# A change to a kernel

A Trainium2 kernel in raw Bass. Each change is traced through the code before it is run; then its result is given, and at the end why.

## The inputs

From the reference program:

~~~python
D_MODEL = 1024
BATCH = 1
SEQ = 256
DEPTH = 2
N_MIXERS = 2
N_DIFF_LAYERS = (DEPTH + 1) // 2
N_SWA_LAYERS = DEPTH // 2
DIFF_HEADS = 8
DIFF_HEAD_DIM = D_MODEL // DIFF_HEADS // 2
DIFF_Q_BLOCK = 128
SWA_Q_HEADS = 16
SWA_KV_HEADS = 4
SWA_GROUP = SWA_Q_HEADS // SWA_KV_HEADS
SWA_HEAD_DIM = D_MODEL // SWA_Q_HEADS
WINDOW = 128
SWA_BLOCK = WINDOW
ROPE_DIM = 64
ROPE_THETA = 10000.0
D_FF = 2816
CONV_WIDTH = 3
PLE_DIM = 256
EPS = 1e-6
DEPTH_2 = 1
HEAD_DIM = 64
DIL_GROUPS = ((128, 1), (512, 4), (2048, 16))
DIL_HEADS_PER_GROUP = 4
N_DIL_HEADS = DIL_HEADS_PER_GROUP * len(DIL_GROUPS)
N_SB_HEADS = 8
DIL_WIDTH = N_DIL_HEADS * HEAD_DIM
DIL_OUT_WIDTH = DIL_HEADS_PER_GROUP * HEAD_DIM
SB_WIDTH = N_SB_HEADS * HEAD_DIM
D_FF_2 = 4 * D_MODEL
BLOCK = 128
RMS_EPS = 1e-6
NEG_INF = -1e30
IN_COLS = 3 * DIL_WIDTH + 3 * SB_WIDTH + 2 * D_MODEL
_drawn_inputs = setup_inputs
def setup_inputs(seed=0):
    out = dict(first_inputs(seed))
    for name, value in second_inputs(seed + 1).items():
        if name != "x":
            out[name + "_2"] = value
    return out
def setup_inputs(seed=0):
    import zlib
    import numpy as np
    out = dict(_drawn_inputs(seed))
    spreads = {}
    factors = {'ple_norm': 5.33,
     'swa_sinks': 8.0,
     'ffn_conv_b': 3.091,
     'norm_mix_g_2': 5.211,
     'b_gate_2': 8.0,
     'norm_mlp_g_2': 3.229,
     'norm_final_g_2': 2.871}
    for name, (base, spread) in spreads.items():
        noise = np.random.default_rng([zlib.crc32(name.encode()), seed]).standard_normal(out[name].shape)
        drawn = base * np.exp(spread * noise) if base else spread * noise
        out[name] = __import__('jax').numpy.asarray(drawn.astype(out[name].dtype))
    for name, factor in factors.items():
        out[name] = (out[name] * factor).astype(out[name].dtype)
    return out
~~~

## The kernel

This version passes the check below. Parts that the changes do not touch are left out, as marked.

~~~python
import math
from contextlib import ExitStack
import numpy as np
import concourse.bass as bass
from concourse import mybir
F32 = mybir.dt.float32
F32R = mybir.dt.float32r
BF16 = mybir.dt.bfloat16
I32 = mybir.dt.int32
ALU = mybir.AluOpType
ACT = mybir.ActivationFunctionType
AX = mybir.AxisListType
P = 128
SEQ = 256
T = SEQ // P
D = 1024
KD = D // P
HALF = 512
# ... lines 19 to 21 left out
EPS = 1e-6
UNIT = 2048
RAW = 3
TURN = 12
# ... lines 26 to 32 stand in the diff
SLOPES = [2.0 ** (-8.0 * (n + 1) / N_DIL) for n in range(N_DIL)]
NEG = -1e30
FAR = 1e33
STAGES = [("qkv0", 12), ("pp0", 1), ("wo0", 4), ("ffn0", 33), ("gate0", 4),
# ... lines 37 to 49 left out
V_ATTN = 80
V_MIX = 96
V_COLS = 104
GAIN = {0: V_ATTN, 1: 0, 2: 16, 3: V_ATTN + 8, 4: 8, 5: 24, 6: V_MIX, 7: 40}
V_MIXG = 32
C_ID = 0
# ... lines 56 to 58 left out
C_COLS = C_FREQ + HD // 2
# ... lines 60 to 74 left out
def three_layer_kernel(nc, x, p, positions, attn_norm, ffn_norm, ple_norm, final_norm, diff_w_qkv,
# ... lines 76 to 79 left out
    with ExitStack() as ctx:
        def sb(name, shape, dt=F32):
            return ctx.enter_context(nc.sbuf_tensor(name, shape, dt))
        def sem(name):
            return ctx.enter_context(nc.semaphore(name))
        raw = sb("raw", [P, RAW, UNIT])
        whi = sb("whi", [P, RING, UNIT], F32R)
        wlo = sb("wlo", [P, RING, UNIT], F32R)
# ... lines 88 to 95 left out
        tab = sb("tab", [P, C_COLS])
        vecT = sb("vecT", [P, V_COLS])
        ones = sb("ones", [P, SEQ])
# ... lines 99 to 111 left out
        zerob = sb("zerob", [P, P], BF16)
        scr = sb("scr", [P, 10368])
        ps = ctx.enter_context(nc.psum_tensor("ps", [P, 8, HALF], F32))
        ident = tab[:, C_ID:C_ID + P]
        xhi, xlo = xs[:, :, 0, :], xs[:, :, 1, :]
        def region(first, size, pattern=None, **kw):
# ... lines 118 to 156 left out
        stg = region(8192, 6 * P, "p (a c) -> p a c", a=6)
# ... lines 158 to 180 left out
        ETb = xn.rearrange("p t c -> p (t c)")[:, 0:1536]
        rel = region(0, 1536, "p (b c) -> p b c", b=3)
        rsq = region(1536, 1536, "p (b c) -> p b c", b=3)
        hg = pp
# ... lines 185 to 194 stand in the diff
        tile0_done = sem("tile0_done")
        bank_done = sem("bank_done")
        diag_ready = sem("diag_ready")
        rB_T = sem("rB_T")
        rB_ready = sem("rB_ready")
        r2_ready = sem("r2_ready")
        ones_set = sem("ones_set")
        zeros_set = sem("zeros_set")
        trig_loaded = sem("trig_loaded")
# ... lines 204 to 211 stand in the diff
        table_loaded = sem("table_loaded")
        vecs_loaded = sem("vecs_loaded")
        p_loaded = sem("p_loaded")
        gmid_loaded = sem("gmid_loaded")
# ... lines 216 to 229 left out
        h_ready = sem("h_ready")
        sumsq_ready = sem("sumsq_ready")
        rstd_ready = sem("rstd_ready")
        xT_ready = sem("xT_ready")
        xhi_ready = sem("xhi_ready")
        xlo_ready = sem("xlo_ready")
# ... lines 236 to 283 left out
        quarter_done = sem("quarter_done")
        out_dve = sem("out_dve")
        out_act = sem("out_act")
# ... lines 287 to 292 stand in the diff
            return w[k0 * P:(k0 + kk) * P, c0:c0 + n].rearrange("(k p) n -> p k n", p=P)
        IN2 = []
        u = U0["in2"]
        IN2.append(("vb", 0, u, 2))
        u += 2
        for kind, cols in (("qb", 512), ("kb", 512)):
            for j in range(cols // 256):
# ... lines 300 to 312 left out
        last_use, next_bank, done = {}, 0, 0
# ... lines 314 to 344 left out
        PP_BANK = ((0, 2), (2, 0))
        TB, OB = 4, 5
        S_AT = {"A": 0, "B": 8, "1": 16, "S": 32, "D": 40}
# ... lines 348 to 356 stand in the diff
                    sp.dma_start(lamb[:, :, :], diff_lambda[0].partition_broadcast(P)).then_inc(trig_loaded, 16)
                    sp.dma_start(sinks[:, :], swa_sinks[0].partition_broadcast(P)).then_inc(trig_loaded, 16)
                    sp.dma_start(tab[:, P:C_COLS], table[:, P:C_COLS]).then_inc(table_loaded, 16)
                def load_vectors():
                    for l in range(2):
                        sp.dma_start(pst[:, l], p[l, 0].rearrange("(t q) c -> q t c", q=P)).then_inc(p_loaded, 16)
                    vec_rows = [(ffn_norm, 0, 16), (ple_norm, 16, 16), (norm_mix_g_2, V_MIXG, 8), (norm_mlp_g_2, 40, 8),
                                (b_gate_2, V_BGATE, 16), (diff_subln, V_SUBLN, 1)]
                    for src, r0, n in vec_rows:
                        sp.dma_start(stg[r0:r0 + n, 0, :], src.rearrange("l (r c) -> (l r) c", c=P)).then_inc(vecs_loaded, 16)
                    sp.dma_start(stg[V_MID:V_MID + 8, 0, :], final_norm.rearrange("(r c) -> r c", c=P)).then_inc(vecs_loaded, 16)
                    for l in range(2):
                        sp.dma_start(stg[0:2 * 2 * FT, 1 + 2 * l, :],
                                     ffn_conv_w[l, 0:2].rearrange("t (m c) -> (t m) c", c=P)).then_inc(vecs_loaded, 16)
                        sp.dma_start(stg[0:2 * FT, 2 + 2 * l, :],
                                     ffn_conv_w[l, 2].rearrange("(m c) -> m c", c=P)).then_inc(vecs_loaded, 16)
                        sp.dma_start(stg[2 * FT:4 * FT, 2 + 2 * l, :],
                                     ffn_conv_b[l].rearrange("(m c) -> m c", c=P)).then_inc(vecs_loaded, 16)
                def load(u, src, kk, i=None):
                    if u >= RAW:
                        sp.wait_ge(*unit_split(u - RAW, i))
                    sp.dma_start(raw[:, u % RAW, :].rearrange("p (k n) -> p k n", k=kk), src)\
                        .then_inc(raw_full[u % RAW], 16)
# ... lines 380 to 382 left out
                def load_ffn(l):
# ... lines 384 to 386 left out
                    load(u0, up[:, :, 0:256], KD)
                    load(u0 + 1, up[:, :, FF:FF + 256], KD)
                    with sp.Fori(0, 8 // FFN_TURN) as i:
                        gate_at = [sp.snap(i * (256 * FFN_TURN) + 256 * (1 + n)) for n in range(FFN_TURN)]
                        val_at = [sp.snap(i * (256 * FFN_TURN) + FF + 256 * (1 + n)) for n in range(FFN_TURN)]
                        down_at = [sp.snap(i * FFN_TURN + n) for n in range(FFN_TURN)]
                        for n in range(FFN_TURN):
                            u = u0 + 3 * (1 + n) - 1
                            for what, src in enumerate((up[:, :, bass.ds(gate_at[n], 256)], up[:, :, bass.ds(val_at[n], 256)],
                                                        down[bass.ds(down_at[n], 1)].rearrange("g p k n -> p (g k) n"))):
                                load(u + what, src, (KD, KD, 2)[what], i)
                    for n, it in enumerate((9, 10)):
                        load(u0 + 26 + 2 * n, up[:, :, 256 * it:256 * (it + 1)], KD)
                        load(u0 + 27 + 2 * n, up[:, :, FF + 256 * it:FF + 256 * (it + 1)], KD)
                    for n in range(3):
                        load(u0 + 30 + n, rows(ffn_w_down[l], 2 * (8 + n), 2, 0, D), 2)
# ... lines 403 to 411 stand in the diff
                            load_trig()
                        if u == RAW + 2:
                            load_vectors()
                load(U0["pp0"], rows(ple_w_proj[0], 0, 2, 0, D), 2)
# ... lines 416 to 419 left out
                for c0 in (D, 0, HALF):
                    for j in range(2):
                        load(u, rows(swa_w_qkv[0], 4 * j, 4, c0, HALF), 4)
                        u += 1
                load(U0["pp1"], rows(ple_w_proj[1], 0, 2, 0, D), 2)
# ... lines 425 to 450 left out
                with sp.Fori(0, 12 // MLP_TURN) as i:
                    up_at = [sp.snap(i * (256 * MLP_TURN) + 256 * (2 + n)) for n in range(MLP_TURN)]
                    down_at = [sp.snap(i * MLP_TURN + (1 + n)) for n in range(MLP_TURN)]
                    for n in range(MLP_TURN):
                        u = u0 + 2 * (2 + n) - 1
                        load(u, up[:, :, bass.ds(up_at[n], 256)], KD, i)
# ... lines 457 to 459 left out
                load(u0 + 31, rows(w_mlp_out_2[0], 30, 2, 0, D), 2)
                sp.wait_ge(out_act, 1)
                sp.dma_start(out[0, 0:P, HALF:D], xn[:, 0, HALF:D]).then_inc(stored, 16)
                sp.wait_ge(out_dve, 1)
                sp.dma_start(out[0, 0:P, 0:HALF], xn[:, 0, 0:HALF]).then_inc(stored, 16)
                sp.wait_ge(out_dve, 2)
                sp.dma_start(out[0, P:2 * P, 0:HALF + HALF // 4], xn[:, 1, 0:HALF + HALF // 4]).then_inc(stored, 16)
                sp.wait_ge(stored, 16 * 2 * T)
            @block.gpsimd
            def _(pool):
                steps = [0]
                def settle(ins):
# ... lines 472 to 479 stand in the diff
                        c = 2 * n + t
                        r = rstd[:, c:c + 1]
                        pool.wait_ge(sumsq_ready, c + 1)
# ... lines 483 to 489 stand in the diff
                            pool.wait_ge(rstd_ready, c + 1)
                            pool.tensor_tensor(r2[:, t:t + 1], r, r, ALU.mult).then_inc(r2_ready, 1)
                def o_rstd(st, qt):
# ... lines 493 to 507 left out
                for t in range(T):
# ... lines 509 to 516 left out
                    pool.tensor_scalar(diag[:, t, :], ident, rboth[:, t:t + 1], None, ALU.mult).then_inc(diag_ready, 1)
                for s, (pr, qt) in enumerate(SB_PAIRS):
                    nk = P * (qt + 1)
                    pool.wait_ge(sb_l, s + 1)
                    for buf, fill in ((sbm, 1.0), (sbp, 0.0)):
                        v = buf[:, 0:4 * nk].rearrange("p (j c) -> p j c", j=4)[:, :, nk - P:nk]
                        pool.affine_select(out=v, in_=v, compare_op=ALU.is_gt, fill=fill, base=0,
                                           pattern=[[0, 4], [-1, P]], channel_multiplier=1).then_inc(sb_sel, 1)
# ... lines 525 to 535 left out
            def _(act):
                split = [0]
                tcount = [0]
                def split_hi(u, i=None):
                    act.wait_ge(raw_full[u % RAW], at(16 * (u // RAW + 1), 16 * TURN // RAW, i))
                    if u >= RING:
                        act.wait_ge(weights_used, at(u - RING + 1, TURN, i))
                    act.activation(whi[:, u % RING, :], raw[:, u % RAW, :], ACT.Copy).then_inc(hi_ready, 1)
                half = [0]
                def split_half(count=1):
                    for _ in range(count):
                        u, a = split[0], half[0]
                        cols = slice(a * UNIT // 2, (a + 1) * UNIT // 2)
                        if a == 0:
                            act.wait_ge(raw_full[u % RAW], 16 * (u // RAW + 1))
                            act.wait_ge(weights_used, u - RING + 1)
                        ins = act.activation(whi[:, u % RING, cols], raw[:, u % RAW, cols], ACT.Copy)
                        ins.then_inc(hi_ready if a else hi_half, 1)
                        split[0] += a
                        half[0] = 1 - a
# ... lines 556 to 566 left out
                def copy_T(dst, src, scale=1.0):
                    act.wait_ge(t_ready, tcount[0] + 1)
                    if scale == 1.0:
                        act.activation(dst, src, ACT.Copy).then_inc(t_free, 1)
                    else:
                        act.activation(dst, src, ACT.Copy, scale=scale).then_inc(t_free, 1)
                    tcount[0] += 1
                def tile_done(name, u, t):
                    if t == 0:
                        act.wait_ge(tile0_done, TM[name])
                    else:
                        act.wait_ge(weights_used, u + 1)
                def preload(n, func):
                    act.activation(warm[:, n:n + 1], nhalf[:, 0:1], func)
                def norm_hi(n, t, hf):
                    for b in (2 * hf, 2 * hf + 1):
                        act.wait_ge(xT_ready, KD * n + 4 * t + b + 1)
                        for k in (2 * b, 2 * b + 1):
                            g = GAIN[n] + k
                            act.activation(xhi[:, k, t * P:(t + 1) * P],
                                           ps[:, 4 + b, (k % 2) * SEQ + t * P:(k % 2) * SEQ + (t + 1) * P],
# ... lines 588 to 594 stand in the diff
                    act.activation(xn[:, t, :], h[:, t, :], ACT.Square, accum_out=ss[:, c:c + 1]).then_inc(sumsq_ready, 1)
                def boundary(n):
                    norm_hi(n, 0, 0)
                    norm_hi(n, 0, 1)
                    norm_sumsq(n, 0)
                    norm_hi(n, 1, 0)
                    norm_hi(n, 1, 1)
                    norm_sumsq(n, 1)
                def rms_row(n):
                    act.wait_ge(rB_T, n + 1)
                    act.activation(rB[:, :], ps[:, (0, 0, 7)[n], 0:SEQ], ACT.Copy).then_inc(rB_ready, 1)
                    if n == 2:
                        act.activation(rBq[:, :], ps[:, 7, 0:SEQ], ACT.Copy, scale=0.125).then_inc(rB_ready, 1)
                def ple_proj(l, hf):
                    u = U0[f"pp{l}"]
                    if hf == 0:
                        act.wait_ge(tile0_done, TM[f"pp{l}"])
                    else:
                        act.wait_ge(weights_used, u + 1)
# ... lines 614 to 616 left out
                def res_done(name, u, t, hf):
                    if 2 * t + hf < 3:
                        act.wait_ge(bank_done, 3 * RES_ORDER.index(name) + 2 * t + hf + 1)
                    else:
                        act.wait_ge(weights_used, u + 1)
                def gate(l, after):
                    n = 3 + 3 * l
                    def bank(t, hf):
# ... lines 625 to 627 left out
                        act.activation(xn[:, t, hf * HALF:(hf + 1) * HALF], ps[:, 2 * t + hf, :], ACT.Sigmoid,
                                       scale=rstd[:, c:c + 1]).then_inc(gate_ready, 1)
# ... lines 630 to 641 left out
                def ffn(l):
# ... lines 643 to 650 left out
                    def low(gv, used):
                        act.wait_ge(weights_used, used)
                        act.activation(ulow[:, gv, :].rearrange("p (j c) -> p j c", j=2),
                                       ps[:, 4 + 2 * gv:6 + 2 * gv, SEQ:2 * SEQ], ACT.Copy).then_inc(low_read[l], 1)
# ... lines 655 to 657 left out
                    def hidden_hi(buf, wait):
                        act.wait_ge(hid_ready[l], wait)
                        act.activation(ohi[:, 2 * buf:2 * buf + 2, :].rearrange("p a c -> p (a c)"), hid[:, buf, :],
                                       ACT.Copy).then_inc(hhi_ready[l], 1)
                    def iteration(it, i=None, ug=None, after=None):
# ... lines 663 to 671 left out
                        else:
                            act.wait_ge(weights_used, after)
# ... lines 674 to 692 left out
                def block_exp(b):
                    a = b % 2
                    act.wait_ge(max_ready, b - a + 2)
                    for j in range(2):
                        ins = act.activation(Eb[:, a, j, :], ps[:, 6 + j, a * SEQ:(a + 1) * SEQ], ACT.Exp,
                                             bias=nmax[:, b, j:j + 1], scale=1.0, accum_out=esum[:, b, j:j + 1])
                    ins.then_inc(exp_ready, 1)
                def o_copy0(st, s):
                    qt, i = BLOCKS[s]
                    b = 8 * st + s
                    act.wait_ge(o_ready, b + 1)
                    c = (4 * st + i) * P
                    act.activation(junk, ps[:, OB, 0:P], ACT.Square, scale=rsum[:, b, 0:1],
# ... lines 706 to 730 stand in the diff
                norm_sumsq(0, 1)
                ahead(0)
                act.wait_ge(trig_arg, 1)
                act.activation(trg[:, 0, :], trg[:, 0, :], ACT.Sin).then_inc(trig_ready, 1)
# ... lines 735 to 763 left out
                def o_hi(first, nt, count, qt, scaled):
# ... lines 765 to 767 left out
                    if scaled:
                        act.activation(dst, src, ACT.Identity, scale=subg).then_inc(ohi_ready, 1)
                    else:
                        act.activation(dst, src, ACT.Copy).then_inc(ohi_ready, 1)
# ... lines 772 to 849 left out
                def swa_hi(s):
# ... lines 851 to 853 left out
                    act.activation(ohi[:, m:m + 3:2, qt * P:(qt + 1) * P], ps[:, OB, 0:2 * P].rearrange("p (a c) -> p a c", c=P),
                                   ACT.Copy).then_inc(swa_hi_ready, 1)
# ... lines 856 to 908 left out
                def sb_hi(s):
                    pr, qt = SB_PAIRS[s]
                    act.wait_ge(o_ready, S_AT["S"] + 2 * s + 2)
                    act.activation(ohi[:, pr:pr + 2, qt * P:(qt + 1) * P], ps[:, OB, 0:2 * P].rearrange("p (a c) -> p a c", c=P),
                                   ACT.Copy).then_inc(sb_hi_ready, 1)
# ... lines 914 to 925 left out
                def dil_hi(s):
                    pr, qt = DIL_PAIRS[s]
                    act.wait_ge(o_ready, S_AT["D"] + s + 1)
                    act.activation(ohi[:, 4 + pr, qt * P:(qt + 1) * P], ps[:, OB, 0:P], ACT.Copy).then_inc(dil_hi_ready, 1)
# ... lines 930 to 992 left out
                def relu_hi(it, i=None):
                    b = it % 3
                    act.wait_ge(weights_used, at(u0 + 2 * it if it else u0 + 1, TURN, i))
                    bank = 4 + 2 * (it % 2)
                    act.activation(rel[:, b, :].rearrange("p (j c) -> p j c", j=2), ps[:, bank:bank + 2, SEQ:2 * SEQ],
                                   ACT.Copy).then_inc(rlow_read, 1)
# ... lines 999 to 1013 left out
                def last_squares(t, c0, c1, n, parts):
                    act.wait_ge(h_ready, 4 * 7 + parts)
                    act.activation(xn[:, t, c0:c1], h[:, t, c0:c1], ACT.Square, accum_out=ssl[:, n:n + 1]).then_inc(sumsq_ready, 1)
                def last_half(t, c0, gains):
                    act.wait_ge(rstd_ready, 17 + t)
                    act.wait_ge(gained, gains)
                    act.activation(xn[:, t, c0:D], pp[:, t, c0:D], ACT.Copy, scale=rstd[:, 16 + t:17 + t]).then_inc(out_act, 1)
# ... lines 1021 to 1031 left out
            def _(dve):
                split = [0]
# ... lines 1034 to 1038 left out
                def split_lo(u, i=None):
                    dve.wait_ge(hi_ready, at(u + 1, TURN, i))
                    dve.tensor_tensor(wlo[:, u % RING, :], raw[:, u % RAW, :], whi[:, u % RING, :].bitcast(F32),
                                      ALU.subtract).then_inc(lo_ready, 1)
                half, halved = [0], [0]
                def split_half(count=1):
                    for _ in range(count):
                        u, a = split[0], half[0]
# ... lines 1047 to 1054 stand in the diff
                        ins = dve.tensor_tensor(wlo[:, u % RING, cols], raw[:, u % RAW, cols], whi[:, u % RING, cols].bitcast(F32),
# ... lines 1056 to 1063 stand in the diff
                    if half[0]:
                        split_half()
                    while split[0] < min(u + RING, NU):
                        split_lo(split[0])
                        split[0] += 1
# ... lines 1069 to 1073 left out
                def tile_done(name, u, t):
                    if t == 0:
                        dve.wait_ge(tile0_done, TM[name])
                    else:
                        dve.wait_ge(weights_used, u + 1)
                def res_done(name, u, t, hf):
                    if 2 * t + hf < 3:
                        dve.wait_ge(bank_done, 3 * RES_ORDER.index(name) + 2 * t + hf + 1)
                    else:
                        dve.wait_ge(weights_used, u + 1)
                def residual(name, u, t, hf):
                    res_done(name, u, t, hf)
                    v = h[:, t, hf * HALF:(hf + 1) * HALF]
                    dve.tensor_tensor(v, ps[:, 2 * t + hf, :], v, ALU.add).then_inc(h_ready, 1)
                def norm_lo(n, t, hf):
                    for b in (2 * hf, 2 * hf + 1):
                        dve.wait_ge(xhi_ready, 2 * KD * n + KD * t + 2 * b + 2)
                        for k in (2 * b, 2 * b + 1):
                            g = GAIN[n] + k
                            c = (k % 2) * SEQ + t * P
                            dve.scalar_tensor_tensor(xlo[:, k, t * P:(t + 1) * P], ps[:, 4 + b, c:c + P], vecT[:, g:g + 1],
                                                     xhi[:, k, t * P:(t + 1) * P].bitcast(F32), ALU.mult, ALU.subtract)\
                                .then_inc(xlo_ready, 1)
# ... lines 1097 to 1168 left out
                def gate(l, t, hf):
                    cols = slice(hf * HALF, (hf + 1) * HALF)
# ... lines 1171 to 1173 left out
                    dve.tensor_tensor(xn[:, t, cols], xn[:, t, cols], pp[:, t, cols], ALU.mult).then_inc(prod_ready, 1)
                    dve.wait_ge(prod_ready, n)
                    dve.tensor_tensor(h[:, t, cols], h[:, t, cols], xn[:, t, cols], ALU.add).then_inc(h_ready, 1)
                def ffn(l):
# ... lines 1178 to 1209 left out
                    def hidden_lo(buf, n):
                        dve.wait_ge(hhi_ready[l], n)
                        dve.tensor_tensor(olo[:, 2 * buf:2 * buf + 2, :].rearrange("p a c -> p (a c)"), hid[:, buf, :],
                                          ohi[:, 2 * buf:2 * buf + 2, :].rearrange("p a c -> p (a c)").bitcast(F32),
                                          ALU.subtract).then_inc(hlo_ready[l], 1)
# ... lines 1215 to 1255 left out
                def o_lo(first, nt, count, qt, scaled):
                    dve.wait_ge(ohi_ready, count + 1)
                    src = ps[:, TB, 0:nt * P].rearrange("p (a c) -> p a c", c=P)
                    dst = olo[:, first:first + nt, qt * P:(qt + 1) * P]
                    hi = ohi[:, first:first + nt, qt * P:(qt + 1) * P].bitcast(F32)
                    if scaled:
                        dve.scalar_tensor_tensor(dst, src, subg, hi, ALU.mult, ALU.subtract).then_inc(olo_ready, 1)
                    else:
# ... lines 1264 to 1280 stand in the diff
                both = trg[:, 0, :].rearrange("p (a t f) -> p a t f", a=2, t=T)
                dve.wait_ge(table_loaded, 16)
                dve.wait_ge(trig_loaded, 16 * 3)
                settle(dve.tensor_copy(posf, posi[:, :]))
                for t in range(T):
                    ins = dve.tensor_scalar(ang[:, t, :], tab[:, C_FREQ:C_FREQ + HD // 2], posf[:, t:t + 1], None, ALU.mult)
# ... lines 1287 to 1290 left out
                for a in range(2):
# ... lines 1292 to 1294 left out
                    settle(dve.tensor_scalar(turns[:, 0:HD], turns[:, 0:HD], MAGIC, None, ALU.subtract))
# ... lines 1296 to 1339 left out
                dve.tensor_scalar(subg, vecT[:, V_SUBLN:V_SUBLN + 1], 1.0 - LAM_INIT, None, ALU.mult).then_inc(vecs_ready, 1)
# ... lines 1341 to 1420 left out
                def swa_lo(s):
# ... lines 1422 to 1424 left out
                    dve.tensor_tensor(olo[:, m:m + 3:2, qt * P:(qt + 1) * P], ps[:, OB, 0:2 * P].rearrange("p (a c) -> p a c", c=P),
                                      ohi[:, m:m + 3:2, qt * P:(qt + 1) * P].bitcast(F32), ALU.subtract).then_inc(o_read, 2)
# ... lines 1427 to 1467 left out
                for t in range(T):
                    dve.wait_ge(h_ready, 22 + 2 * t)
# ... lines 1470 to 1477 left out
                def in2_evac(n):
# ... lines 1479 to 1489 left out
                    dve.wait_ge(weights_used, u + 1)
# ... lines 1491 to 1506 left out
                def sb_lo(s):
                    pr, qt = SB_PAIRS[s]
                    cols = slice(qt * P, (qt + 1) * P)
                    dve.wait_ge(sb_hi_ready, s + 1)
                    dve.tensor_tensor(olo[:, pr:pr + 2, cols], ps[:, OB, 0:2 * P].rearrange("p (a c) -> p a c", c=P),
                                      ohi[:, pr:pr + 2, cols].bitcast(F32), ALU.subtract).then_inc(o_read, 2)
# ... lines 1513 to 1534 left out
                def dil_lo(s):
                    pr, qt = DIL_PAIRS[s]
                    cols = slice(qt * P, (qt + 1) * P)
# ... lines 1538 to 1575 left out
                for j in range(4):
                    if j % 2 == 0:
                        dve.wait_ge(weights_used, U0["sbup"] + j // 2 + 1)
                    dve.wait_ge(gates_ready, j + 1)
                    dve.tensor_tensor(mB[:, j, :], ps[:, j, :], gb[:, 2 * j:2 * j + 2, :].rearrange("p a c -> p (a c)"), ALU.mult)
                def merge_lo(j):
                    dve.wait_ge(mhi_ready, j + 1)
                    dve.tensor_tensor(xlo[:, 2 * j:2 * j + 2, :], mB[:, j, :].rearrange("p (a c) -> p a c", c=SEQ),
                                      xhi[:, 2 * j:2 * j + 2, :].bitcast(F32),
                                      ALU.subtract).then_inc(mlo_ready, 1)
                for j in range(4):
                    if j < 3:
                        dve.wait_ge(dilup_done, j + 1)
                    else:
                        dve.wait_ge(weights_used, U0["dilup"] + 1)
# ... lines 1591 to 1606 left out
                def square_lo(it, i=None):
# ... lines 1608 to 1617 left out
                    dve.tensor_tensor(olo[:, 2 * b:2 * b + 2, :].rearrange("p a c -> p (a c)"), rsq[:, b, :],
                                      ohi[:, 2 * b:2 * b + 2, :].rearrange("p a c -> p (a c)").bitcast(F32),
                                      ALU.subtract).then_inc(rlo_ready, 1)
# ... lines 1621 to 1634 left out
                def last_residual(t, bank, c0, c1):
                    v = h[:, t, c0:c1]
                    dve.scalar_tensor_tensor(v, ps[:, bank, 0:c1 - c0], r2[:, t:t + 1], v, ALU.mult, ALU.add).then_inc(h_ready, 1)
                def last_gain(t, c0, c1, parts):
                    dve.wait_ge(h_ready, 4 * 7 + parts)
# ... lines 1640 to 1662 left out
            def _(pe):
                tuse = [0]
                def mm(o, l, r, start, stop):
                    return pe.matmul(o, l, r, start=start, stop=stop, skip_group_check=True)
                def slot(ring, u, kk):
                    return ring[:, u % RING, :].rearrange("p (k n) -> p k n", k=kk)
                def tm_half(u, t, hi, lo, kk, bank, start, stop, xwait=None, i=None, k0=0, wait=None):
# ... lines 1670 to 1672 left out
                    wh, wl = slot(whi, u, kk), slot(wlo, u, kk)
# ... lines 1674 to 1677 left out
                    for k in range(kk):
                        if xwait is not None:
                            pe.wait_ge(xlo_ready, xwait + KD * t + k + 1)
# ... lines 1681 to 1688 left out
                    if t == 1:
                        ins.then_inc(weights_used, 1)
                    elif stop:
                        ins.then_inc(tile0_done, 1)
                def fm_half(u, m, hi, lo, kk, bank, xwait=None, i=None, k0=0, last=1, signal=None, part=None):
                    wh, wl = slot(whi, u, kk), slot(wlo, u, kk)
# ... lines 1695 to 1697 left out
                    for k in range(kk) if part is None else part:
                        if xwait is not None and m == 0:
                            pe.wait_ge(xlo_ready, xwait + KD + max(k + 1, 2))
# ... lines 1701 to 1703 left out
                    if m == last and k == kk - 1:
                        ins.then_inc(weights_used, 1)
                    elif signal is not None:
                        ins.then_inc(signal, 1)
                def up_high(u, m, bank, part, start, xwait=None):
                    wh = slot(whi, u, KD)
                    for k in part:
                        if xwait is not None:
                            pe.wait_ge(xlo_ready, xwait + KD + max(k + 1, 2))
# ... lines 1713 to 1715 left out
                def up_low(u, m, bank, start):
                    wl = slot(wlo, u, KD)
# ... lines 1718 to 1720 left out
                def up_unit(u, bank, low_first, i=None, between=None):
# ... lines 1722 to 1729 left out
                    else:
                        for m in range(2):
                            up_high(u, m, bank, range(KD), True)
                        for m in range(2):
                            ins = up_low(u, m, bank, False)
                    ins.then_inc(weights_used, 1)
                def row_piece(u, t, b, hi, lo, kk, bank, c0, w, start, stop, k0=0, signal=None, by=1):
                    wh, wl = slot(whi, u, kk), slot(wlo, u, kk)
                    if t + b == 0:
                        pe.wait_ge(*unit_split(u))
                    for k in range(kk):
                        xh = hi[:, k0 + k, t * P:(t + 1) * P]
                        xl = lo[:, k0 + k, t * P:(t + 1) * P]
                        mm(ps[:, bank, 0:w], xh, wh[:, k, c0:c0 + w], start and k == 0, False)
                        mm(ps[:, bank, 0:w], xh, wl[:, k, c0:c0 + w], False, False)
                        ins = mm(ps[:, bank, 0:w], xl, wh[:, k, c0:c0 + w], False, stop and k == kk - 1)
# ... lines 1746 to 1755 stand in the diff
                        for k in (2 * b, 2 * b + 1):
                            c = (k % 2) * SEQ + t * P
                            ins = pe.transpose(ps[:, 4 + b, c:c + P], h[:, t, k * P:(k + 1) * P], ident)
                        ins.then_inc(xT_ready, 1)
                BY_BANK = [(j, t, b) for t in range(T) for b in range(2) for j in range(2)]
                def last_rows(u, hi, lo, k0s, n, places, order=BY_BANK, before=()):
                    for i, (j, t, b) in enumerate(order):
# ... lines 1763 to 1765 left out
                        row_piece(u + j, t, b, hi, lo, 2, 2 * t + b, b * HALF, HALF, False, j == 1, k0s[j],
                                  None if j == 0 else weights_used if t and b else bank_done, 2 if t and b else 1)
                        if i in places:
                            norm_T(n, *divmod(places.index(i), 2))
# ... lines 1770 to 1785 left out
                def qk_T(c, name, t, srcs):
                    t_begin(f"{name}{t}")
                    pe.wait_ge(rope_ready, 2 * c + t + 1)
                    for n, src in enumerate(srcs):
                        ins = pe.transpose(ps[:, TB, n * P:(n + 1) * P], src, ident)
                    ins.then_inc(t_ready, 1)
                def flat_tiles(t, n):
                    return [rotA[:, t, i * P:(i + 1) * P] for i in range(n)]
                def keep_busy(n):
                    for _ in range(n):
# ... lines 1796 to 1806 stand in the diff
                    tm_half(base + 2 * c + j, t, xhi, xlo, 4, (0, 2, 6)[c] + t, j == 0, j == 1,
                            None if xwait is None else xwait + 4 * j, k0=4 * j)
                def chunk_piece(u, j, t, a, bank):
                    done = None
# ... lines 1811 to 1853 stand in the diff
                for t in range(T):
                    chunk_half(u, 2, 0, t)
                    qk_T(0, "0q0", t, flat_tiles(t, 4))
                pe.wait_ge(p_loaded, 32)
                pe.wait_ge(rope_read, 2)
                for b in range(2):
                    for k in range(2):
                        for t in range(T):
                            ins = pe.transpose(ps[:, b, k * SEQ + t * P:k * SEQ + (t + 1) * P],
                                               pst[:, b, t, k * P:(k + 1) * P], ident)
                    ins.then_inc(pT_ready, 1)
                pe.wait_ge(vecs_loaded, 16 * 13)
                pe.transpose(ps[:, 5, 0:V_ROWS], stg[0:V_ROWS, 0, :], ident[0:V_ROWS, 0:V_ROWS])
                n = 4 * FT
                for a in range(4):
                    ins = pe.transpose(ps[:, 5, 80 + a * n:80 + (a + 1) * n], stg[0:n, 1 + a, :], ident[0:n, 0:n])
# ... lines 1870 to 1958 left out
                def first_ups(u, n, between=None):
# ... lines 1960 to 1966 left out
                    up_low(u, 1, 4, False).then_inc(weights_used, 1)
# ... lines 1968 to 2031 left out
                def gate(l):
# ... lines 2033 to 2038 left out
                    last_rows(U0[f"gate{l}"] + 2, xhi, xlo, (4, 6), n + 1, (5, 6), before=((0, lambda: pe.wait_ge(xlo_ready, 2 * KD * (n + 1))),))
# ... lines 2040 to 2275 left out
                last_rows(U0["wout"] + 2, xhi, xlo, (4, 6), 7, (2, 4, 6), before=((0, lambda: pe.wait_ge(mlo_ready, 4)),))
# ... lines 2277 to 2303 left out
def kernel(**inputs):
# ... lines 2305 to 2312 left out
    table = constants()
# ... lines 2314 to 2319 left out
~~~

## The check

Each version is built for the chip and then run in the instruction-level simulator with its race detector on. The run must end, and the outputs must be finite and agree with the reference within bounds. A version can fail by a data race, a semaphore race, a deadlock, NaN or inf, wrong values, a read of memory that it has not written, or a refusal by the build. The simulator fills memory that was never written with NaN and refuses most reads of bytes that still belong to an earlier tile.

## Change 1, to the kernel above

~~~diff
--- before.py
+++ after.py
@@ -26,7 +26,7 @@
 FFN_TURN = TURN // 3
 MLP_TURN = TURN // 2
 RING = 4
-WARM0 = 40
+WARM0 = 30
 LAM_INIT = 0.8 - 0.6 * math.exp(0.0)
 DIL_GROUPS = ((128, 1), (512, 4), (2048, 16))
 N_DIL = 12
@@ -185,10 +185,11 @@
         gfin = region(6144, D)
         gmid = region(6144, D)
         raw_full = [sem(f"raw_full{s}") for s in range(RAW)]
-        first_half = sem("first_half")
+        first_rows = [sem(f"first_rows{n}") for n in range(4)]
         first_lo = sem("first_lo")
         hi_ready = sem("hi_ready")
         first_cast = sem("first_cast")
+        rows_cast = sem("rows_cast")
         hi_half = sem("hi_half")
         lo_ready = sem("lo_ready")
         weights_used = sem("weights_used")
@@ -204,8 +205,8 @@
         gates_ready = sem("gates_ready")
         dilup_done = sem("dilup_done")
         prod_ready = sem("prod_ready")
-        h_loaded = [sem(f"h_loaded{t}") for t in range(T)]
-        ident_loaded = sem("ident_loaded")
+        h_loaded = [sem(f"h_loaded{b}") for b in range(4)]
+        ident_set = sem("ident_set")
         gain0_loaded = sem("gain0_loaded")
         gain0_T = sem("gain0_T")
         gain0_ready = sem("gain0_ready")
@@ -287,6 +288,9 @@
         stored = sem("stored")
         def column(m, i):
             return slice(m, m + 1) if i is None else bass.ds(i * (2 * FFN_TURN) + m, 1)
+        x_blocks = [(h[:, :, b * SEQ:(b + 1) * SEQ], x[0, :, b * SEQ:(b + 1) * SEQ].rearrange("(t q) c -> q t c", q=P)) for b in range(4)]
+        def first_piece(ring, u, k, n):
+            return ring[:, u, k * HALF:(k + n) * HALF]
         def unit_split(u, i=None):
             return lo_ready, at(u + 1, TURN, i)
         def rows(w, k0, kk, c0, n):
@@ -348,9 +352,20 @@
         with nc.Block() as block:
             @block.sync
             def _(sp):
-                sp.dma_start(h[:, 0, :], x[0, 0:P, :]).then_inc(h_loaded[0], 16)
-                sp.dma_start(stg[0:16, 5, :], attn_norm.rearrange("l (r c) -> (l r) c", c=P)).then_inc(gain0_loaded, 16)
                 wq = diff_w_qkv[0]
+                def load_x(b):
+                    sp.dma_start(*x_blocks[b]).then_inc(h_loaded[b], 16)
+                def load_first(u, k, n, done):
+                    sp.dma_start(first_piece(raw, u, k, n).rearrange("p (k n) -> p k n", n=HALF),
+                                 rows(wq, 4 * u + k, n, 0, HALF)).then_inc(done, 16)
+                load_x(0)
+                load_first(0, 1, 1, first_rows[1])
+                load_x(1)
+                load_first(0, 3, 1, raw_full[0])
+                load_x(2)
+                load_first(1, 0, 2, first_rows[3])
+                load_x(3)
+                load_first(1, 2, 2, raw_full[1])
                 def load_trig():
                     sp.dma_start(posi[:, :], positions[0].rearrange("(t p) -> p t", p=P),
                                  allow_slow_non_contiguous=True).then_inc(trig_loaded, 16)
@@ -403,9 +418,7 @@
                 u = U0["qkv0"]
                 for c0 in (0, D, 2 * D, HALF, D + HALF, 2 * D + HALF):
                     for j in range(2):
-                        if u == 1:
-                            sp.wait_ge(first_half, 16)
-                        if u:
+                        if u > 1:
                             load(u, rows(wq, 4 * j, 4, c0, HALF), 4)
                         u += 1
                         if u == RAW:
@@ -472,8 +485,11 @@
                     steps[0] += 1
                     ins.then_inc(pool_step, 1)
                     pool.wait_ge(pool_step, steps[0])
+                pool.memset(zerob[:, :], 0.0).then_inc(zeros_set, 1)
                 pool.memset(ones[:, :], 1.0).then_inc(ones_set, 1)
-                pool.memset(zerob[:, :], 0.0).then_inc(zeros_set, 1)
+                pool.wait_ge(ones_set, 1)
+                pool.affine_select(out=ident, in_=ones[:, 0:P], compare_op=ALU.is_equal, fill=0.0, base=0,
+                                   pattern=[[-1, P]], channel_multiplier=1).then_inc(ident_set, 1)
                 settle(pool.memset(nhalf, -0.5))
                 def norm_rstd(n):
                     for t in range(T):
@@ -483,7 +499,7 @@
                         settle(pool.tensor_scalar(r, ss[:, c:c + 1], 1.0 / D, EPS, ALU.mult, ALU.add))
                         pool.tensor_tensor(r, r, nhalf[:, 0:1], ALU.pow).then_inc(rstd_ready, 1)
                         if n in (1, 4):
-                            pool.wait_ge(ident_loaded, 16)
+                            pool.wait_ge(ident_set, 1)
                             pool.wait_ge(rstd_ready, c + 1)
                             pool.tensor_scalar(diag[:, t, :], ident, r, None, ALU.mult).then_inc(diag_ready, 1)
                         if n == 7:
@@ -588,7 +604,8 @@
                                            ACT.Identity, scale=vecT[:, g:g + 1]).then_inc(xhi_ready, 1)
                 def norm_sumsq(n, t):
                     if n == 0:
-                        act.wait_ge(h_loaded[t], 16)
+                        for b in range(4):
+                            act.wait_ge(h_loaded[b], 16)
                     else:
                         act.wait_ge(h_ready, 4 * (n - 1) + 2 * t + 2)
                     c = 2 * n + t
@@ -706,25 +723,30 @@
                                    accum_out=oss[:, st, qt, i:i + 1])
                     act.activation(xn[:, qt, c:c + P], ps[:, OB, 0:P], ACT.Identity, scale=rsum[:, b, 0:1])\
                         .then_inc(o_read, 1)
-                first = raw[:, 0, :].rearrange("p (k n) -> p k n", k=4)
-                act.dma_start(tab[:, 0:P], table[:, 0:P]).then_inc(ident_loaded, 16)
-                act.dma_start(first[:, 0:2], rows(diff_w_qkv[0], 0, 2, 0, HALF)).then_inc(first_half, 16)
-                act.dma_start(first[:, 2:4], rows(diff_w_qkv[0], 2, 2, 0, HALF)).then_inc(raw_full[0], 16)
-                act.dma_start(h[:, 1, :], x[0, P:2 * P, :]).then_inc(h_loaded[1], 16)
+                act.dma_start(stg[0:16, 5, :], attn_norm.rearrange("l (r c) -> (l r) c", c=P)).then_inc(gain0_loaded, 16)
+                for k in (0, 2):
+                    act.dma_start(first_piece(raw, 0, k, 1), diff_w_qkv[0][k * P:(k + 1) * P, 0:HALF]).then_inc(first_rows[k], 16)
                 act.wait_ge(ones_set, 1)
                 act.activation(warm[:, 6:7], ones[:, 0:1], ACT.Identity)
-                def first_hi(u, a, done):
-                    cols = slice(a * UNIT // 2, (a + 1) * UNIT // 2)
-                    act.wait_ge(raw_full[u], 16)
-                    act.activation(whi[:, u, cols], raw[:, u, cols], ACT.Copy).then_inc(done, 1)
+                def first_xhi(b):
+                    for k in (2 * b, 2 * b + 1):
+                        act.wait_ge(xT_ready, k + 1)
+                        g = GAIN[0] + k
+                        act.activation(xhi[:, k, :], ps[:, 4 + b, (k % 2) * SEQ:(k % 2 + 1) * SEQ], ACT.Identity,
+                                       scale=vecT[:, g:g + 1]).then_inc(xhi_ready, 2)
+                def first_hi(u, k, n, loaded, done):
+                    act.wait_ge(loaded, 16)
+                    act.activation(first_piece(whi, u, k, n), first_piece(raw, u, k, n), ACT.Copy).then_inc(done, 1)
                 act.wait_ge(gain0_ready, 1)
-                norm_hi(0, 0, 0)
-                first_hi(0, 1, hi_ready)
-                norm_hi(0, 0, 1)
-                norm_hi(0, 1, 0)
-                first_hi(1, 0, hi_half)
-                norm_hi(0, 1, 1)
-                first_hi(1, 1, hi_ready)
+                first_xhi(0)
+                first_hi(0, 1, 1, first_rows[1], rows_cast)
+                first_hi(0, 2, 1, first_rows[2], rows_cast)
+                first_xhi(1)
+                first_hi(0, 3, 1, raw_full[0], hi_ready)
+                first_xhi(2)
+                first_hi(1, 0, 2, first_rows[3], rows_cast)
+                first_xhi(3)
+                first_hi(1, 2, 2, raw_full[1], hi_ready)
                 split[0] = 2
                 ahead(-1)
                 norm_sumsq(0, 0)
@@ -1047,8 +1069,6 @@
                         cols = slice(a * UNIT // 2, (a + 1) * UNIT // 2)
                         if a:
                             dve.wait_ge(hi_ready, u + 1)
-                        elif u == 0:
-                            dve.wait_ge(first_cast, 1)
                         else:
                             halved[0] += 1
                             dve.wait_ge(hi_half, halved[0])
@@ -1056,8 +1076,6 @@
                                                 ALU.subtract)
                         if a:
                             ins.then_inc(lo_ready, 1)
-                        elif u < 2:
-                            ins.then_inc(first_lo, 1)
                         split[0] += a
                         half[0] = 1 - a
                 def ahead(u):
@@ -1264,17 +1282,30 @@
                         dve.tensor_tensor(dst, src, hi, ALU.subtract).then_inc(olo_ready, 1)
                 dve.wait_ge(gain0_T, 1)
                 dve.tensor_copy(vecT[:, V_ATTN:V_ATTN + 16], ps[:, 0, 0:16]).then_inc(gain0_ready, 1)
-                dve.wait_ge(first_half, 16)
-                dve.tensor_copy(whi[:, 0, 0:UNIT // 2], raw[:, 0, 0:UNIT // 2]).then_inc(first_cast, 1)
-                split_half()
+                def first_xlo(b):
+                    for k in (2 * b, 2 * b + 1):
+                        dve.wait_ge(xhi_ready, 2 * k + 2)
+                        g = GAIN[0] + k
+                        dve.scalar_tensor_tensor(xlo[:, k, :], ps[:, 4 + b, (k % 2) * SEQ:(k % 2 + 1) * SEQ], vecT[:, g:g + 1],
+                                                 xhi[:, k, :].bitcast(F32), ALU.mult, ALU.subtract).then_inc(xlo_ready, 2)
+                def first_low(u, k, n, cast, done):
+                    dve.wait_ge(*cast)
+                    dve.tensor_tensor(first_piece(wlo, u, k, n), first_piece(raw, u, k, n), first_piece(whi, u, k, n).bitcast(F32),
+                                      ALU.subtract).then_inc(done, 1)
+                dve.wait_ge(first_rows[0], 16)
+                dve.tensor_copy(first_piece(whi, 0, 0, 1), first_piece(raw, 0, 0, 1)).then_inc(first_cast, 1)
+                first_low(0, 0, 1, (first_cast, 1), first_lo)
                 dve.wait_ge(gain0_ready, 1)
-                norm_lo(0, 0, 0)
-                split_half()
-                norm_lo(0, 0, 1)
-                norm_lo(0, 1, 0)
-                split_half()
-                norm_lo(0, 1, 1)
-                split_half()
+                first_xlo(0)
+                first_low(0, 1, 1, (rows_cast, 1), first_lo)
+                first_xlo(1)
+                dve.wait_ge(rows_cast, 2)
+                first_low(0, 2, 2, (hi_ready, 1), lo_ready)
+                first_xlo(2)
+                first_low(1, 0, 2, (rows_cast, 3), first_lo)
+                first_xlo(3)
+                first_low(1, 2, 2, (hi_ready, 2), lo_ready)
+                split[0] = 2
                 ahead(-1)
                 ang = trg[:, 1, 0:2 * HD // 2].rearrange("p (t f) -> p t f", t=T)
                 turns = trg[:, 2, :]
@@ -1746,10 +1777,7 @@
                     if signal is not None:
                         ins.then_inc(signal, by)
                 def norm_T(n, t, hf):
-                    if n == 0:
-                        pe.wait_ge(h_loaded[t], 16)
-                    else:
-                        pe.wait_ge(h_ready, 4 * (n - 1) + 2 * t + hf + 1)
+                    pe.wait_ge(h_ready, 4 * (n - 1) + 2 * t + hf + 1)
                     for b in (2 * hf, 2 * hf + 1):
                         if t:
                             pe.wait_ge(xlo_ready, 2 * KD * n + 2 * b + 2)
@@ -1796,11 +1824,17 @@
                         mm(ps[:, 3, 0:P], zerob[:, :], zerob[:, :], True, True)
                 pe.wait_ge(zeros_set, 1)
                 keep_busy(WARM0)
-                pe.wait_ge(ident_loaded, 16)
+                pe.wait_ge(ident_set, 1)
                 pe.wait_ge(gain0_loaded, 16)
                 pe.transpose(ps[:, 0, 0:16], stg[0:16, 5, :], ident[0:16, 0:16]).then_inc(gain0_T, 1)
-                for hf in range(2):
-                    norm_T(0, 0, hf)
+                def first_T(b):
+                    pe.wait_ge(h_loaded[b], 16)
+                    for k in (2 * b, 2 * b + 1):
+                        for t in range(T):
+                            c = (k % 2) * SEQ + t * P
+                            ins = pe.transpose(ps[:, 4 + b, c:c + P], h[:, t, k * P:(k + 1) * P], ident)
+                        ins.then_inc(xT_ready, 1)
+                first_T(0)
                 pe.wait_ge(gain0_ready, 1)
                 u = U0["qkv0"]
                 def chunk_half(base, c, j, t, xwait=None):
@@ -1811,43 +1845,55 @@
                     if a:
                         done = weights_used if t else tile0_done if j else None
                     wh, wl = slot(whi, u, 4), slot(wlo, u, 4)
-                    if u == 0:
-                        ks = (2 * a, 2 * a + 1)
-                        high = lambda k: xhi[:, k, t * P:(t + 1) * P]
-                        pe.wait_ge(*((hi_ready, 1) if a else (first_cast, 1)))
-                        for k in ks:
-                            pe.wait_ge(xhi_ready, KD * t + k + 1)
-                            mm(ps[:, bank + t, :], high(k), wh[:, k, :], k == 0, False)
-                        pe.wait_ge(*((lo_ready, 1) if a else (first_lo, 1)))
-                        for k in ks:
-                            mm(ps[:, bank + t, :], high(k), wl[:, k, :], False, False)
-                        for k in ks:
-                            pe.wait_ge(xlo_ready, KD * t + k + 1)
-                            ins = mm(ps[:, bank + t, :], xlo[:, k, t * P:(t + 1) * P], wh[:, k, :], False, False)
-                        if t and a:
-                            ins.then_inc(weights_used, 1)
-                        return
-                    if u == 1 and t + a == 0:
-                        pe.wait_ge(first_lo, u + 1)
-                    elif t + a == 0 or u < 2 and t == 0:
+                    if t + a == 0:
                         pe.wait_ge(*unit_split(u))
                     for k in (2 * a, 2 * a + 1):
-                        if u < 2:
-                            pe.wait_ge(xlo_ready, KD * t + 4 * j + k + 1)
                         xh, xl = xhi[:, 4 * j + k, t * P:(t + 1) * P], xlo[:, 4 * j + k, t * P:(t + 1) * P]
                         mm(ps[:, bank + t, :], xh, wh[:, k, :], j + k == 0, False)
                         mm(ps[:, bank + t, :], xh, wl[:, k, :], False, False)
                         ins = mm(ps[:, bank + t, :], xl, wh[:, k, :], False, j == 1 and k == 3)
                     if done is not None:
                         ins.then_inc(done, 1)
-                for a in range(2):
-                    chunk_piece(0, 0, 0, a, 0)
-                    norm_T(0, 1, a)
-                for a in range(2):
-                    chunk_piece(0, 0, 1, a, 0)
-                for t in range(T):
-                    for a in range(2):
-                        chunk_piece(1, 1, t, a, 0)
+                def first_mm(x_, w_, k, t, start=False, stop=False):
+                    return mm(ps[:, t, :], x_[:, k, t * P:(t + 1) * P], first_piece(w_, k // 4, k % 4, 1), start, stop)
+                def high_high(ks, cast):
+                    for k, w in zip(ks, cast):
+                        pe.wait_ge(*w)
+                        pe.wait_ge(xhi_ready, 2 * k + 2)
+                        for t in range(T):
+                            first_mm(xhi, whi, k, t, k == 0)
+                def low_high(ks):
+                    for k in ks:
+                        pe.wait_ge(xlo_ready, 2 * k + 2)
+                        for t in range(T):
+                            first_mm(xlo, whi, k, t)
+                def high_low(ks, low):
+                    pe.wait_ge(*low)
+                    for t in range(T):
+                        for k in ks:
+                            ins = first_mm(xhi, wlo, k, t, False, k == 7)
+                        if t == 0 and k == 7:
+                            ins.then_inc(tile0_done, 1)
+                    if k in (3, 7):
+                        ins.then_inc(weights_used, 1)
+                high_high((0,), ((first_cast, 1),))
+                high_low((0,), (first_lo, 1))
+                high_high((1,), ((rows_cast, 1),))
+                low_high((0,))
+                first_T(1)
+                low_high((1,))
+                high_low((1,), (first_lo, 2))
+                high_high((2, 3), ((rows_cast, 2), (hi_ready, 1)))
+                low_high((2, 3))
+                first_T(2)
+                high_low((2, 3), (lo_ready, 1))
+                high_high((4, 5), ((rows_cast, 3), (rows_cast, 3)))
+                low_high((4, 5))
+                first_T(3)
+                high_low((4, 5), (first_lo, 3))
+                high_high((6, 7), ((hi_ready, 2), (hi_ready, 2)))
+                low_high((6, 7))
+                high_low((6, 7), (lo_ready, 2))
                 for j in range(2):
                     for t in range(T):
                         chunk_half(u, 1, j, t)
~~~

### Trace

1. Hunks in order.
 - `WARM0` 40 to 30: fewer dummy matmuls into bank 3.
 - Semaphores: `first_half` becomes `first_rows[0..3]`; `rows_cast` added; `h_loaded` has four entries, by column block; `ident_loaded` becomes `ident_set`.
 - `x_blocks` and `first_piece` helpers added.
 - SP: x in four column blocks of both row tiles, interleaved with pieces of raw units 0 and 1; the load loop starts at u = 2.
 - Pool: zerob first, then ones, then `affine_select` builds `ident` on chip.
 - `norm_rstd` waits `ident_set`; `norm_sumsq(0)` waits all four `h_loaded`.
 - ACT: gain and rows 0, 2 loaded on its queue; `first_xhi`, `first_hi`.
 - DVE: `first_xlo`, `first_low`, `split[0] = 2`.
 - PE: `first_T`, `first_mm`, three product groups, banks 0, 1 and 4 to 7; `chunk_piece` simplified.

2. Loads. `x_blocks[b]` pairs `h[:, :, 256b:256b+256]`, shape [128, 2, 256], with x rearranged to q t c, [128, 2, 256]. `load_first(0,1,1)` writes k = 1 of unit 0 from rows 128 to 255; `(0,3,1)` goes to `raw_full[0]`; `(1,0,2)` uses `rows(wq, 4, 2, ...)`, matching k = 4, 5; `(1,2,2)` starts at 6. ACT loads k = 0, 2 as [128, 512] into `first_piece(raw, 0, k, 1)`, [128, 512]. All eight k rows have one writer. Each of `first_rows[0..3]` receives 16 once. `raw_full[0]` and `raw_full[1]` get 16 each, as a unit's single count, so later waits at `16 * (u // RAW + 1)` keep their totals.

3. Does a later reuse of raw slot 0 assume `raw_full[0]` covers all of unit 0? `load(3)` waits `unit_split(0)`, lo_ready at 1. That increment is `first_low(0, 2, 2, (hi_ready, 1), lo_ready)`. It follows reads of rows 0 and 1 in DVE order, but `first_lo` reads of raw rows 0, 1 precede on the same in-order engine. The ACT reads of rows 1, 2, 3 precede `hi_ready` 1 in ACT order. Semaphore updates are engine-attached on completion and both queues are strict FIFO, so earlier reads are finished. Unit 1 likewise: `lo_ready` 2 follows `first_lo` 3. The old code ordered halves the same way, with `first_lo` ahead of `lo_ready`.

4. Identity. `tab[:, 0:128]` was loaded by ACT; now Pool writes it. Pool memsets ones, waits `ones_set` 1, then `affine_select` with `is_equal`, channel_multiplier 1, pattern [[-1, 128]]: value p - c; keep in_ where p - c = 0, else 0.0. That yields identity. The later `affine_select` uses the same keep-where-true form with `is_gt`. SP's table load covers only `P:C_COLS`, so bytes are disjoint. Who reads `ident`? Among the printed readers, PE waits `ident_set`; Pool's `diag` waits it for n 1 and 4; other readers on PE follow in order. Pool line `tensor_scalar(diag[:, t, :], ident, rboth...)` is same-engine, much later and after its own settle waits. No remaining printed line names `ident_loaded`; a left-out one cannot be seen.

5. Gain load moved to the ACT queue: `stg[0:16, 5, :]`, same `gain0_loaded`, waited by PE. `load_vectors` writes `stg` slots 0 to 4 only. `gain0_T` writes bank 0 columns 0 to 15 on PE; DVE copies bank 0 to `vecT` and raises `gain0_ready`; PE waits `gain0_ready` 1 before bank 0 matmuls. Between them `first_T(0)` writes bank 4 only. Closed.

6. Transposes. `first_T(b)` fills bank 4 + b: k = 2b at columns 0 to 255, k = 2b+1 at 256 to 511. The increment sits in the `for t` or the `for k` body? `ins.then_inc(xT_ready, 1)` is indented with `for t`, inside `for k`, so two increments per b, eight total. `first_xhi` waits `xT_ready` k + 1. For b = 0, k = 0 ACT waits 1 and then reads bank 4 columns 0 to 255. PE at that moment may be transposing k = 1 into bank 4, columns 256 to 511. Question: is the PE write of bank 4 ordered with the ACT read?

7. `xT_ready` 1 comes on completion of the second transpose of k = 0. PE then issues transposes for k = 1 into `ps[:, 4, 256:384]` and `384:512` with no wait. ACT's k = 0 activation needs `xT_ready` 1, `gain0_ready` 1. For b = 0 `gain0_ready` arrives after `gain0_T` plus a DVE copy, which nothing orders after k = 1's transposes. For b = 1, `first_T(1)` follows `low_high((0,))`; ACT waits `xT_ready` 3 in `first_xhi(1)` and may then start while k = 3's transposes write bank 5. The Trainium skill's PSUM page says two engines on the same bank and quadrant at once raise `PSUM_COLLISION`, disjoint columns included. Nothing orders them. The previous `norm_T` placed its increment differently: `for k` loop, then `ins.then_inc(xT_ready, 1)` outside the k loop, one per bank per t, so ACT read bank 4 + b only after both k were transposed, and for t = 1 PE waited `xlo_ready` before writing that bank again. That care is missing in `first_T`.

8. Counts of `xT_ready`: `norm_hi` waits `KD * n + 4 * t + b + 1`; boundary 0 had 2 × 4 = 8 increments, now 8. Indentation check of `first_T`: `for k` at one level, `for t` deeper, `c` and `ins` deeper, and `ins.then_inc` at the level of `for t`. The reading in step 7 stands, and `first_xhi` waiting on k + 1 up to 8 agrees with it.

9. ACT and DVE on the same bank: `first_xlo(0)` k = 0 waits `xhi_ready` 2, given by ACT's k = 0. DVE then reads bank 4 while ACT reads k = 1 from bank 4. Disjoint columns, same bank and quadrants, and read against read is also named a collision. The prior `norm_lo` waited `2*b + 2`, the whole bank's pair, before reading. So a second unordered pair exists: ACT k = 1 against DVE k = 0, in every b.

10. Remaining places. `xhi_ready` totals 16, as 2 × KD; `xlo_ready` 16. Accumulation: bank 0 and 1 each start at k = 0 with `start`; all later products have start False; `k == 7` stops. `weights_used`: raised at (2, 3) and (6, 7), total 2; `tile0_done` once. `high_low((0,))` waits `first_lo` 1, sequences 2 and 3 match DVE order. `rows_cast` reaches 1, 2, 3 in ACT order. DVE's unit 0 rows 2, 3 wait `rows_cast` 2 and `hi_ready` 1. `high_high` (0) needs `xhi_ready` 2 from ACT, which needs only `first_T(0)` and `gain0_ready`: no cycle. `first_T(1)` waits only loads. Banks 4 to 7 are not shared with banks 0 and 1.

11. Values would come out right in ordering of data, since each column range is waited for. The fault ranked first is the bank sharing: DVE reads bank 4 for k = 0 directly after `xhi_ready` 2 while ACT starts k = 1 on the same bank as soon as `xT_ready` 2 holds, normally already true. With PE writing k odd while ACT reads k even, the same exposure repeats. The forecast is a PSUM bank conflict, reported as a data race; the residual doubt is whether the check flags disjoint columns of one bank.

Verdict before the run: it fails with a data race (chance of passing: 22 in 100).

### Result

The version failed with a data race.

~~~text
PsumBankConflict: PSUM bank conflict (core 0): Activation READ(ps) and the earlier PE WRITE(ps) both use PSUM bank 4, partitions 0-31, and nothing orders them: the earlier instruction is PE instruction #35 and engine Activation is only synchronized with PE instructions through #33.
Prior Instruction I-5119 :  PE Matmult out=[dt.float32@ps_set+2432:[[4096, 128], [1, 128]]] in=[dt.float32@tab_set:[[1184, 128], [1, 128]], dt.float32@h_set+1152:[[2048, 128], [1, 128]]] start_tensor_calc=True stop_tensor_calc=True is_transpose=True tile_size=(128, 128) tile_position=(0, 0)  update:S[xT_ready]++1
Current Instruction I-794 : ACT Activation out=[dt.float32r@xs_set:[[4096, 128], [1, 256]]] in=[dt.float32@ps_set+2048:[[4096, 128], [1, 256]], 0, dt.float32@vecT_set+80:[[104, 128], [1, 1]], 0] func=ActivationFunctionType.Identity  update:S[xhi_ready]+=2
~~~

## Trying a fix

Step 7 found this: I-794 is `first_xhi(0)`'s k = 0 read of bank 4; I-5119 at 2432 is the k = 1, t = 1 transpose, PE #35, beyond #33. ACT must wait for both k. Step 9's DVE read needs the same cure, since both ACT reads must precede it.

~~~diff
--- before.py
+++ after.py
@@ -731,5 +731,5 @@
                 def first_xhi(b):
                     for k in (2 * b, 2 * b + 1):
-                        act.wait_ge(xT_ready, k + 1)
+                        act.wait_ge(xT_ready, 2 * b + 2)
                         g = GAIN[0] + k
                         act.activation(xhi[:, k, :], ps[:, 4 + b, (k % 2) * SEQ:(k % 2 + 1) * SEQ], ACT.Identity,
@@ -1285,5 +1285,5 @@
                 def first_xlo(b):
                     for k in (2 * b, 2 * b + 1):
-                        dve.wait_ge(xhi_ready, 2 * k + 2)
+                        dve.wait_ge(xhi_ready, 4 * b + 4)
                         g = GAIN[0] + k
                         dve.scalar_tensor_tensor(xlo[:, k, :], ps[:, 4 + b, (k % 2) * SEQ:(k % 2 + 1) * SEQ], vecT[:, g:g + 1],
~~~

`xT_ready` at 2b + 2 covers all four transposes of bank 4 + b, and `xhi_ready` at 4b + 4 covers both ACT reads, so PE, ACT and DVE take each bank in turn. Totals stay 8 and 16. PE posts each bank's transposes before it waits on that bank's results, so no cycle appears. PE passes `xlo_ready` 16 before banks 4 to 7 are reused. The remaining risk is a second fault in left-out lines or in the new start-up order. Chance of passing: 87 in 100.

The patched version passed the check.

The run confirms that both waits together pass the simulator; the patched version was not run on a chip. The patch cures the conflict. It gives up overlaps within a bank, among them ACT on an even k with PE's transposes of the odd k, and DVE on the even k with ACT on the odd one. The PE pair could also be mended in `first_T`, by raising `xT_ready` by 2 after the k loop. The DVE hunk was not tested alone.

## Why change 1 failed

The deciding rule is from the Trainium skill's PSUM page: two engines may not use one bank and 32-partition quadrant at once, even at disjoint columns. Before the change, `norm_T`'s increment once per bank and row tile, its `xlo_ready` wait before the second row tile's transposes, and `norm_lo`'s wait for both k kept that order.

A chip would meet the fault whenever the accesses overlap (not run): the page reports an error and wrong reads.

The trace in hindsight. The forecast was right, and step 7 decided it.

Step 11's ranking, "The fault ranked first is the bank sharing: DVE reads bank 4", was not borne out: the message names PE and ACT.

The result settles step 11's doubt: disjoint columns of one bank are flagged. The DVE/ACT pair of step 9 was not reported in the failing run; the code shows it, and the patched version removes it, since DVE waits until ACT has read both k of a bank. Step 4's `diag` order rests partly on left-out lines.

To carry over. When a handover through PSUM is made finer, with a semaphore count per column range instead of per bank, check that the producer and every reader of one bank and quadrant stay ordered over the whole bank, not just over the columns handed over.
